# A change to a kernel

A Trainium2 kernel in raw Bass. Each change is traced through the code before it is run; then its result is given, and at the end why.

## The inputs

From the reference program:

~~~python
D_MODEL = 1024
BATCH = 1
SEQ = 512
DEPTH = 2
HEAD_DIM_ATTN = 64
N_HEADS_SB = 8
N_HEADS_DIL = 8
WIDTH_SB = N_HEADS_SB * HEAD_DIM_ATTN
WIDTH_DIL = N_HEADS_DIL * HEAD_DIM_ATTN
ATTN_WIDTH = WIDTH_SB + WIDTH_DIL
DIL_CONFIGS = ((128, 1), (512, 4), (2048, 16))
Q_BLOCK = 128
NUM_BUCKETS = 32
MAX_DISTANCE = 2048
N_HEADS_MLSTM = 8
HEAD_DIM_MLSTM = D_MODEL // N_HEADS_MLSTM
MLSTM_WIDTH = N_HEADS_MLSTM * HEAD_DIM_MLSTM
MLSTM_CHUNK = 128
CONV_WIDTH = 4
FORGET_BIAS_LO = 3.0
FORGET_BIAS_HI = 6.0
D_FF = 2816
N_EVEN = (DEPTH + 1) // 2
N_ODD = DEPTH // 2
EPS = 1e-6
RMS_EPS = 1e-6
LN_EPS = 1e-5
MIX_WIDTH = D_MODEL
POOL_WIDTH = MIX_WIDTH // 2
POOL_WINDOWS = (2, 4, 8, 16)
POOL_GROUPS = len(POOL_WINDOWS)
POOL_GROUP_DIM = POOL_WIDTH // POOL_GROUPS
SSM_WIDTH = MIX_WIDTH - POOL_WIDTH
SSM_GROUP_DIM = 16
SSM_GROUPS = SSM_WIDTH // SSM_GROUP_DIM
SSM_STATE = 64
DT_MIN = 0.001
DT_MAX = 0.1
CONV_CHANNELS = D_MODEL
CONV_KERNEL = 31
N_EVEN_2 = (DEPTH + 1) // 2
def setup_inputs(seed=0):
    out = dict(first_inputs(seed))
    for name, value in second_inputs(seed + 1).items():
        if name != "x":
            out[name + "_2"] = value
    return out
def setup_inputs(seed=0):
    import zlib
    import numpy as np
    out = dict(_drawn_inputs(seed))
    spreads = {}
    factors = {'mlstm_head_g': 21.919,
     'even_norm_2': 3.741,
     'pool_scale_2': 7.115,
     'ssm_log_dt_2': 41.688,
     'ssm_a_re_2': 64.0,
     'ssm_a_im_2': 37.752,
     'ssm_b_re_2': 55.376,
     'ssm_b_im_2': 50.432,
     'ssm_c_re_2': 54.648,
     'ssm_c_im_2': 51.72,
     'odd_norm_2': 4.361,
     'conv_b_2': 22.722,
     'conv_ln_g_2': 18.569,
     'conv_ln_b_2': 51.012}
    for name, (base, spread) in spreads.items():
        noise = np.random.default_rng([zlib.crc32(name.encode()), seed]).standard_normal(out[name].shape)
        drawn = base * np.exp(spread * noise) if base else spread * noise
        out[name] = jnp.asarray(drawn.astype(out[name].dtype))
    for name, factor in factors.items():
        out[name] = (out[name] * factor).astype(out[name].dtype)
    return out
~~~

## The kernel

This version passes the check below. Parts that the changes do not touch are left out, as marked.

~~~python
from contextlib import ExitStack
import numpy as np
import concourse.bass as bass
from concourse import mybir
F32 = mybir.dt.float32
F32R = mybir.dt.float32r
ALU = mybir.AluOpType
ACT = mybir.ActivationFunctionType
AX = mybir.AxisListType
P = 128
T = 512
D = 1024
KD = D // P
FF = 2816
KF = FF // P
DN = (8, 8, 6)
NB_BUCKETS = 32
RING = 4
SLOT = KD * P
AHEAD = RING - 1
HEADS = 8
EPS_RMS = 1e-6
EPS_LN = 1e-5
CONV_K = 31
PAD = CONV_K - 1
POOL_TAPS = 7
MCONV_K = 4
NSTATE_T = 16
STEP = 4
CH = 2 * 16
NCH = T // STEP
TWO_PI = 6.2831845
ROUND = 12582912.0
NEG = -1e30
STRIP_W = 5 * P
OFF = (0, 512, 896, 1152)
PACKED = 1280
SECTIONS = []
for _name, _kinds in (("ffn0", "f"), ("attn", "a"), ("ffn1", "f"), ("ffn2", "f"), ("mlstm", "m"),
                      ("ffn3", "f"), ("even", "e"), ("odd", "o")):
    SECTIONS += {
        "f": [(_name + ".gu", 2 * KF), (_name + ".dn", len(DN) * KD)],
        "a": [("attn.qk", 16), ("attn.v", 8), ("attn.out", 8)],
        "m": [("mlstm.qk", 16), ("mlstm.v", 8), ("mlstm.o", 8), ("mlstm.out", 8)],
        "e": [("even.in", 16), ("even.glu", 4), ("even.out", 8)],
        "o": [("odd.in", 24), ("odd.out", 8)],
    }[_kinds]
BLK, TILE = {}, {}
_b = _t = 0
for _name, _n in SECTIONS:
    BLK[_name], TILE[_name] = _b, _t
    _b += _n
    _t += KD if _name.endswith(("dn", "glu")) else _n
NBLK = dict(SECTIONS)
BLOCKS = _b
SPLIT = {}
_c = 0
for _name, _n in (("ffn0", 8), ("attn", 8), ("ffn1", 8), ("ffn2", 8), ("mlstm", 8), ("ffn3", 8), ("even", 8),
                  ("glu", 4), ("even.y", 8), ("odd", 8), ("odd.y", 8), ("final", 8)):
    SPLIT[_name] = _c
    _c += _n
TNO = {}
_c = 0
for _name, _n in SPLIT.items():
    TNO[_name] = _c
    _c += 0 if _name.startswith("ffn") else 4 if _name == "glu" else 8
POSTS = ["ffn0", "attn", "ffn1", "ffn2", "mlstm", "ffn3"]
FOLLOWS = {"ffn0": "attn", "attn": "ffn1", "ffn1": "ffn2", "ffn2": "mlstm", "mlstm": "ffn3", "ffn3": "even"}
EVENT = {"ffn0.pre": 0, "odd.pre": 2 * len(POSTS) + 1, "final": 2 * len(POSTS) + 2}
for _i, _name in enumerate(POSTS):
    EVENT[_name + ".post"] = 2 * _i + 1
    EVENT[FOLLOWS[_name] + ".pre"] = 2 * _i + 2
ADDED = {"ffn0.pre": 0, "odd.pre": 7 + 18 * len(POSTS), "final": 13 + 18 * len(POSTS)}
for _i, _name in enumerate(POSTS):
    ADDED[_name] = 7 + 18 * _i
VEC = {}
_c = 0
for _name, _n in (("norm_g", 96), ("even_norm", 8), ("odd_norm", 8), ("final_norm", 8), ("pool_scale", 4),
                  ("ssm_d", 4), ("conv_b", 8), ("ln_g", 8), ("ln_b", 8), ("head_g", 8), ("conv_w", 31 * 8),
                  ("mconv_w", 4 * 16), ("log_dt", 16), ("a_re", 16), ("a_im", 16), ("b_i", 1), ("b_f", 1)):
    VEC[_name] = _c
    _c += _n
NVEC = _c
GCOL = {"ffn0.pre": 0, "ffn0.post": 8, "attn.pre": 16, "attn.post": 24, "ffn1.pre": 32, "ffn1.post": 40,
        "ffn2.pre": 48, "ffn2.post": 56, "mlstm.pre": 64, "mlstm.post": 72, "ffn3.pre": 80, "ffn3.post": 88,
        "even.pre": VEC["even_norm"], "odd.pre": VEC["odd_norm"], "final": VEC["final_norm"]}
C_ID, C_TRI, C_ONE, C_INV = 0, P, 2 * P, 3 * P
NCONST = C_INV + 64
def skewed(scratch):
    w = HEADS * STRIP_W
    return bass.AP(tensor=scratch.tensor, offset=scratch.offset + w + P - 1,
                   ap=[[w - 1, P], [STRIP_W, HEADS], [1, T]])
def build(nc, x_in, weights, vecs, consts, rel_bias, buckets, w_gates, pool_w, bst, cst, scratch, turn, out):
    ctx = ExitStack()
    with ctx:
        def sem(name):
            return ctx.enter_context(nc.semaphore(name))
        def chunks(ap, n=None):
            return ap.rearrange("p (a n) -> p a n", n=n or T)
        def at(buf, i):
            return buf[:, bass.ds(i, 1), :].rearrange("p a n -> p (a n)")
        base = (nc.sbuf_base + 31) // 32 * 32
        X, XH, XL, HF, MIX = 0, 4096, 8192, 12288, 16384
        RAW = MIX + 24576
        WH = RAW + RING * SLOT
        REST = WH + RING * SLOT
        def place(name, col, cols, dtype=F32):
            return nc.alloc_sbuf_tensor_at(name + "_sb", [P, cols], dtype, offset=base + 4 * col)
        x = chunks(place("x", X, 4096)[:, :])
        xh = chunks(place("xh", XH, 4096, F32R)[:, :])
        xl = chunks(place("xl", XL, 4096, F32R)[:, :])
        xs = place("xs", XH, 8192)
        xh_f = xh.bitcast(F32)
        sq = chunks(xs[:, 0:4096])
        hf_f = place("hf", HF, 4096)
        hf = chunks(hf_f[:, :])
        mix = place("mix", MIX, 24576)
        hh = chunks(place("hh", MIX, KF * T, F32R)[:, :])
        hl = chunks(place("hl", MIX + KF * T, KF * T, F32R)[:, :])
        raw = chunks(place("raw", RAW, RING * SLOT)[:, :], SLOT)
        wh = chunks(place("wh", WH, RING * SLOT, F32R)[:, :], SLOT)
        wl = chunks(place("wl", RAW, RING * SLOT, F32R)[:, :], SLOT)
        wh_f, hh_f = wh.bitcast(F32), hh.bitcast(F32)
        rest = [REST]
        def sb(name, cols):
            rest[0] += cols
            return place(name, rest[0] - cols, cols)
        cst_sb = sb("consts", NCONST)
        vec = sb("vecs", (NVEC + 7) // 8 * 8)[:, 0:NVEC]
        rstd = sb("rstd", T)
        std = sb("std", T)
        acc = sb("acc", T)
        small = sb("small", 320)
        wg = sb("wg", KD * 2 * HEADS)
        pw = sb("pw", T)
        gain = sb("gain", 17 * NSTATE_T)
        def region0(start, n):
            return mix[:, start:start + n]
        sg = hf[:, 0:2, :]
        ht = hf[:, 2:4, :]
        ident = cst_sb[:, C_ID:C_ID + P]
        negtri = cst_sb[:, C_TRI:C_TRI + P]
        ones = cst_sb[:, C_ONE:C_ONE + P]
        negones = sb("negones", P)
        eps = sb("eps", 8)
        inv_d = sb("inv_d", 8)[:, 0:1]
        cols = sb("cols", 32)
        spare_cols = sb("spare_cols", 40)
        spare_next = [0]
        def unused():
            spare_next[0] += 1
            return spare_cols[:, spare_next[0] - 1:spare_next[0]]
        x_sq, root, rate_post, rate_pre, both = (cols[:, 4 * j:4 * j + 4] for j in range(5))
        diag_post, diag_pre = std, acc
        gauge = chunks(xs[:, :])
        gauge_mix = chunks(region0(0, 16 * T))
        gauge0 = chunks(region0(0, 8 * T))
        def region(start, n):
            return mix[:, start:start + n]
        qkT = chunks(region(0, 16 * T))
        va = chunks(region(8192, 4 * T))
        vd = chunks(region(10240, 4 * T))
        strip = chunks(region(12288, HEADS * T))
        mqk = chunks(region(0, 16 * T))
        mv = region(8192, 4 * D).rearrange("p (a n) -> p a n", n=D)
        sigo = chunks(region(12288, KD * T))
        uin = chunks(region(0, 8 * T))
        zin = chunks(region(4096, 8 * T))
        cos_f, sin_f, dec_f = (region(8192 + NSTATE_T * NCH * j, NSTATE_T * NCH) for j in range(3))
        ut_f = region(14336, NSTATE_T * NCH)
        lag_f = [region(16384 + 2048 * q, 2048) for q in range(2)]
        toep_f = region(20480, 2048)
        y_hi = chunks(place("y_hi", MIX + 10240, 4 * T, F32R)[:, :])
        y_lo = chunks(place("y_lo", MIX + 12288, 4 * T, F32R)[:, :])
        y_hi_f = y_hi.bitcast(F32)
        gpad = region(0, KD * (T + PAD)).rearrange("p (a n) -> p a n", n=T + PAD)
        cc = chunks(region(4608, KD * T))
        zz = chunks(region(8704, KD * T))
        banks = ctx.enter_context(nc.psum_tensor("banks", [P, 8, T], F32))
        lin = [banks[:, i, :] for i in range(4)]
        ps_n = banks[:, 7, :]
        w_loaded = [sem(f"w_loaded{i}") for i in range(RING)]
        x_loaded = [sem(f"x_loaded{i}") for i in range(KD)]
        cols_summed = sem("cols_summed")
        root_ready = sem("root_ready")
        diag_ready = sem("diag_ready")
        spread = sem("spread")
        line_out = sem("line_out")
        gates_loaded = sem("gates_loaded")
        h_mul = sem("h_mul")
        x_squared = sem("x_squared")
        fresh_ready = sem("fresh_ready")
        blocks_done = sem("blocks_done")
        tiles_freed = sem("tiles_freed")
        gate_act = sem("gate_act")
        in_loaded = sem("in_loaded")
        consts_loaded = sem("consts_loaded")
        squares = sem("squares")
        sumsq_ready = sem("sumsq_ready")
        acc_ready = sem("acc_ready")
        branch_sq = sem("branch_sq")
        gate_scaled = sem("gate_scaled")
        g_mul = sem("g_mul")
        tap_prod = sem("tap_prod")
        tap_sum = sem("tap_sum")
        std_ready = sem("std_ready")
        rstd_ready = sem("rstd_ready")
        xn_ready = sem("xn_ready")
        scaled = sem("scaled")
        x_ready = sem("x_ready")
        prep = sem("prep")
        prep_act = sem("prep_act")
        prep_pe = sem("prep_pe")
        strip_line = sem("strip_line")
        strip_out = sem("strip_out")
        strip_in = sem("strip_in")
        out_done = sem("out_done")
        pool_turn = sem("pool_turn")
        tab = sem("tab")
        tab_sin = sem("tab_sin")
        decay_set = sem("decay_set")
        gain_chain = sem("gain_chain")
        lag_b = sem("lag_b")
        b_kept = sem("b_kept")
        b_turned = sem("b_turned")
        b_taken = sem("b_taken")
        u_out = sem("u_out")
        u_in = sem("u_in")
        s_in = sem("s_in")
        s_step = sem("s_step")
        s_state = sem("s_state")
        lag_c = sem("lag_c")
        k_made = sem("k_made")
        k_taken = sem("k_taken")
        k_moved = sem("k_moved")
        y_made = sem("y_made")
        y_taken = sem("y_taken")
        y_out = sem("y_out")
        y_in = sem("y_in")
        w_hi = sem("w_hi")
        w_split = sem("w_split")
        t_ready = sem("t_ready")
        hi_ready = sem("hi_ready")
        h_hi = sem("h_hi")
        h_lo = sem("h_lo")
        a_oh = sem("a_oh")
        m_hh = sem("m_hh")
        m_out = sem("m_out")
        a_abs = sem("a_abs")
        a_ex = sem("a_ex")
        a_exp = sem("a_exp")
        a_ln = sem("a_ln")
        a_mx = sem("a_mx")
        a_odl = sem("a_odl")
        a_oev = sem("a_oev")
        a_oev2 = sem("a_oev2")
        a_osb = sem("a_osb")
        a_p = sem("a_p")
        a_rc = sem("a_rc")
        a_rl = sem("a_rl")
# ... lines 261 to 316 left out
        def g_of(name, c):
            col = GCOL[name] + c
            return vec[:, col:col + 1]
# ... lines 320 to 332 left out
        def first_high(act, b):
            act.wait_ge(w_loaded[b], 16)
            act.activation(wh[:, b, :], raw[:, b, :], ACT.Copy).then_inc(w_hi, 1)
        def first_low(eng, b):
            eng.wait_ge(w_hi, b + 1)
            eng.tensor_tensor(wl[:, b, :], raw[:, b, :], wh_f[:, b, :], ALU.subtract).then_inc(w_split, 1)
# ... lines 339 to 358 left out
        NMX, LSUM, RL = 288, 296, 304
        def col(c, n=16):
            return small[:, c:c + n]
# ... lines 362 to 365 left out
        LB = NB_BUCKETS + 1
# ... lines 367 to 400 left out
        def link(dve, ins):
            chain[0] += 1
            ins.then_inc(prep, 1)
            dve.wait_ge(prep, chain[0])
        def prep_vector(dve):
# ... lines 406 to 408 left out
            dve.memset(eps[:, 1:2], EPS_LN)
            dve.memset(negones[:, :], -1.0).then_inc(tiles_freed, FREE0)
            dve.memset(unused(), 0.0).then_inc(h_lo, 2)
            dve.memset(unused(), 0.0).then_inc(h_mul, 2)
# ... lines 413 to 421 left out
        def halve_vector(dve):
            for c in (8, 40, 56, 88):
                dve.tensor_scalar(vec[:, c:c + 8], vec[:, c:c + 8], 0.5, None, ALU.mult).then_inc(halved, 1)
# ... lines 425 to 480 left out
        def zcols(kb):
            return (banks[:, 0, :], banks[:, 1, 0:384], banks[:, 2, 0:256], banks[:, 2, 256:384])[kb]
        def packed(buf, kb):
            return buf[:, OFF[kb]:OFF[kb] + T - P * kb]
        def two(buf):
            return buf[:, 0:T], buf[:, T:PACKED].rearrange("p (a n) -> p a n", a=2)
# ... lines 487 to 512 left out
        def attention_tensor(pe):
            with pe.Fori(0, 4) as i:
                for e in range(2):
                    rows = slice(64 * e, 64 * e + 64)
                    u = 2 * i + e
                    def scores(qb):
                        pe.wait_ge(a_sadd, 4 * u + qb + 1)
                        pe.matmul(banks[:, 3 + qb % 2, 0:P * (qb + 1)], qdp[rows, P * qb:P * (qb + 1)],
                                  kdp[rows, 0:P * (qb + 1)], start=True, stop=True).then_inc(a_s, 1)
                    def turn(qb):
                        pe.wait_ge(a_p, 4 * u + qb + 1)
                        pe.wait_ge(a_tc, 4 * u + qb + 1)
                        for kb in range(qb + 1):
                            last = pe.transpose(banks[:, 5, P * kb:P * (kb + 1)],
                                                ssb[qb % 2][:, P * kb:P * (kb + 1)], ident)
                        last.then_inc(a_t, 1)
                    if e == 0:
                        pe.wait_ge(a_staged, i + 1)
                    pe.wait_ge(a_w, u + 1)
                    for kb in range(4):
                        last = pe.matmul(zcols(kb), kp[rows, P * kb:P * (kb + 1)], qp[rows, P * kb:T],
                                         start=(kb != 3), stop=False, skip_group_check=True)
                    last.then_inc(a_z, 1)
                    scores(0)
                    scores(1)
                    pe.wait_ge(a_sp, u + 1)
                    for kb in range(4):
                        dst = zcols(kb)
                        last = pe.matmul(dst, negtri, packed(sp_[e], kb), start=False, stop=(kb == 3),
                                         skip_group_check=True)
                        for later in range(kb + 1, 4):
                            last = pe.matmul(dst[:, P * (later - kb):T - P * kb], negones[:, :],
                                             packed(sp_[e], later), start=False, stop=True,
                                             skip_group_check=True)
                    last.then_inc(a_rc, 1)
                    turn(0)
                    scores(2)
                    turn(1)
                    scores(3)
                    turn(2)
                    pe.wait_ge(a_wm, u + 1)
                    pe.wait_ge(a_vst, i + 1)
                    if e == 0:
                        pe.wait_ge(a_oev, i + 1)
                    for kb in range(4):
                        last = pe.matmul(banks[rows, 6, P * kb:T], vp[:, P * kb + 64 * e:P * kb + 64 * e + 64],
                                         packed(wk[e], kb), start=(kb == 0), stop=(kb == 3),
                                         skip_group_check=True)
                    last.then_inc(a_osb, 1)
                    turn(3)
                    pe.wait_ge(a_tc, 4 * u + 5)
                    if e == 0:
                        pe.wait_ge(a_oev2, i + 1)
                    for kb in range(4):
                        last = pe.matmul(banks[rows, 7, P * kb:T], vdp[:, P * kb + 64 * e:P * kb + 64 * e + 64],
                                         packed(pT[e], kb), start=(kb == 0), stop=(kb == 3),
                                         skip_group_check=True)
                    last.then_inc(a_odl, 1)
            pe.wait_ge(a_oev, 5)
            pe.wait_ge(a_oev2, 5)
# ... lines 573 to 778 left out
            def link(ins):
                chain[0] += 1
                ins.then_inc(g_chain, 1)
                dve.wait_ge(g_chain, chain[0])
# ... lines 783 to 843 left out
        def mlstm_pool(pool):
# ... lines 845 to 848 left out
            with pool.Fori(0, 4) as i:
                for e in range(2):
                    u = 2 * i + e
                    pool.wait_ge(m_hid, u + 1)
                    pool.tensor_copy(ms_sel[e], ident[0:HEADS, bass.ds(u, 1)].to_broadcast([HEADS, P]))
                    pool.tensor_copy(ms_c[e].unsqueeze(2), ccols[:, :, bass.ds(u, 1)])
                    pool.tensor_copy(ms_g[e], vec[:, bass.ds(u + VEC["head_g"], 1)]).then_inc(m_staged, 1)
                for e in range(2):
# ... lines 857 to 878 left out
        GAIN_B, GAIN_C, DECAY = (0, 4 * NSTATE_T), (8 * NSTATE_T, 12 * NSTATE_T), 16 * NSTATE_T
        def by_tile(buf, n=NCH):
            return buf.rearrange("p (t n) -> p t n", n=n)
        def by_lag(buf):
            return buf.rearrange("p (t k c) -> p t k c", t=NSTATE_T, k=STEP)
        def tile_of(buf, n):
            return buf[:, NCH * n:NCH * (n + 1)]
# ... lines 886 to 888 left out
            def link(ins):
                made[0] += 1
                ins.then_inc(gain_chain, 1)
                dve.wait_ge(gain_chain, made[0])
            def lag_gain(at_, k):
                return gain[:, at_:at_ + STEP * NSTATE_T].rearrange("p (t k) -> p t k", k=STEP)[:, :, k]
# ... lines 895 to 914 left out
        def lagged_vector(dve, signal, dst, gains, src, tmp, second, n=0):
            def g(which):
                a = gains[which]
                return (gain[:, a:a + STEP * NSTATE_T].rearrange("p (t k) -> p t k", k=STEP).unsqueeze(3)
                        .to_broadcast([P, NSTATE_T, STEP, CH]))
            def v(which):
                return (src[which].rearrange("p (t c) -> p t c", c=CH).unsqueeze(2)
                        .to_broadcast([P, NSTATE_T, STEP, CH]))
            tt = dve.tensor_tensor
            tt(by_lag(dst[0]), g(0), v(0), ALU.mult).then_inc(signal, 1)
# ... lines 925 to 932 left out
        def tables_vector(dve):
            ts, tt = dve.tensor_scalar, dve.tensor_tensor
            dve.wait_ge(iota_ready, 1)
            shape = [P, NSTATE_T, NCH]
            tt(by_tile(sin_f), iota_t.unsqueeze(1).to_broadcast(shape), col(PHI).unsqueeze(2).to_broadcast(shape),
               ALU.mult).then_inc(tab, 1)
            dve.wait_ge(tab, 1)
# ... lines 940 to 946 left out
        def tables_scalar(act):
            act.wait_ge(tab, 5)
            act.activation(sin_f, sin_f, ACT.Sin, scale=TWO_PI)
            act.activation(cos_f, cos_f, ACT.Sin, scale=TWO_PI).then_inc(tab_sin, 1)
        def even_in_tensor(pe, first_three):
            name = "even.in"
            def dense(m):
                pe.wait_ge(w_split, BLK[name] + m + 1)
                if m >= 4:
                    pe.wait_ge(tiles_freed, FREE0 + TILE[name] + m - 3)
                block_mm(pe, lin[m % 4], m % 4, xh, xl)
# ... lines 958 to 1026 left out
        def even_tensor(pe):
            for g in range(4):
                pe.wait_ge(e_pool, g + 1)
                pe.wait_ge(y_taken, 4)
                if g >= 2:
                    pe.wait_ge(t_ready, TNO["even.y"] + g - 1)
                pe.matmul(banks[:, 4 + g % 2, :], pw[:, P * g:P * (g + 1)], r_pool[g], start=True,
                          stop=True).then_inc(e_pm, 1)
            pe.wait_ge(xn_ready, SPLIT["glu"] + 4)
            pe.wait_ge(tiles_freed, FREE0 + TILE["even.glu"])
            for b in range(4):
                pe.wait_ge(w_split, BLK["even.glu"] + b + 1)
                if b >= 2:
                    pe.wait_ge(tiles_freed, FREE0 + TILE["even.glu"] + 2 * b - 2)
                for vg in range(2):
                    for k in range(4):
                        last = product3(pe, lin[2 * (b % 2) + vg], b, 4 * vg + k, y_hi[:, k, :], y_lo[:, k, :],
                                        k == 0, k == 3)
                last.then_inc(blocks_done, 1)
# ... lines 1046 to 1197 left out
        def even_load(pool):
            for dst, src in ((b_raw[0], bst[0]), (b_raw[1], bst[1]), (c_raw[0], cst[0]), (c_raw[1], cst[1])):
                pool.dma_start(dst, src).then_inc(e_loaded, 16)
            pool.iota(iota_t, [[STEP, NCH]], base=0, channel_multiplier=0,
                      allow_small_or_imprecise_dtypes=True).then_inc(iota_ready, 1)
        def even_pool(pool):
            for s in range(1, 4):
                low_part(pool, "even.in", s)
            pool.memset(toep_f, 0.0)
            pool.tensor_copy(by_tile(dec_f), gain[:, DECAY:DECAY + NSTATE_T].unsqueeze(2)
                             .to_broadcast([P, NSTATE_T, NCH])).then_inc(decay_set, 1)
            pool.wait_ge(decay_set, 1)
            pool.memset(by_tile(dec_f)[:, :, 0:1], 0.0).then_inc(decay_set, 1)
# ... lines 1211 to 1231 left out
                act.dma_start(by_tile(y_back)[CH * j:CH * (j + 1), :, :],
                              turn[1, :, NCH * j:NCH * (j + 1)].rearrange("(bl c) n -> c bl n", c=CH)
                              ).then_inc(y_in, 16)
        sig_o = chunks(region(12800, KD * T))
        mean = region(16896, T)
        tap_acc = sig_o
        taps = [region(17408 + T * j, T) for j in range(POOL_TAPS)]
        def odd_tensor(pe):
            for c in range(KD):
                pe.wait_ge(o_conv, c + 3)
                last = pe.matmul(banks[:, 6, :], ones, cc[:, c, :], start=(c == 0), stop=(c == KD - 1))
            last.then_inc(o_sum, 1)
            sumsq_of(pe, squares, 0)
        def odd_scalar(act):
            act.wait_ge(o_v, 1)
            def gate_and_taps(i):
                for s in range(2):
                    if s or not isinstance(i, int):
                        high_part(act, "odd.in", 2 * s, 4 * i)
                    high_part(act, "odd.in", 2 * s + 1, 4 * i)
                    act.wait_ge(blocks_done, BLK["odd.in"] + 2 * s + 2 + 4 * i)
                    g = gpad[:, bass.ds(2 * i + s, 1), PAD:PAD + T].rearrange("p a n -> p (a n)")
                    act.activation(g, lin[2 * s], ACT.Copy)
                    act.activation(at(sig_o, 2 * i + s), lin[2 * s + 1], ACT.Sigmoid).then_inc(tiles_freed, 2)
                    act.wait_ge(g_mul, 2 * i + s + 1)
                    act.wait_ge(tap_sum, POOL_TAPS * (2 * i + s) + 1)
                    for j in range(POOL_TAPS):
                        tap = CONV_K - POOL_TAPS + j
                        g = gpad[:, bass.ds(2 * i + s, 1), tap:tap + T].rearrange("p a n -> p (a n)")
                        w = vec[:, bass.ds(2 * CONV_K * i + (VEC["conv_w"] + CONV_K * s + tap), 1)]
                        act.activation(taps[j], g, ACT.Copy, scale=w).then_inc(tap_prod, 1)
            gate_and_taps(0)
            with act.Fori(1, 4) as i:
                gate_and_taps(i)
            with act.Fori(0, 2) as i:
                for m in range(4):
                    high_part(act, "odd.in", m, 4 * i + 16)
                    act.wait_ge(blocks_done, BLK["odd.in"] + 17 + m + 4 * i)
                    act.activation(at(zz, 4 * i + m), lin[m], ACT.Silu).then_inc(tiles_freed, 1)
            for c in range(KD):
                act.wait_ge(o_cen, c + 2)
                act.activation(sq[:, c, :], cc[:, c, :], ACT.Square).then_inc(squares, 1)
            take_std(act, "odd.ln")
            for c in range(KD):
                act.wait_ge(o_n, c + 1)
                b = VEC["ln_b"] + c
                act.activation(cc[:, c, :], cc[:, c, :], ACT.Silu, bias=vec[:, b:b + 1]).then_inc(o_s, 1)
            split_high(act, "odd.y")
            for s in range(NBLK["odd.out"]):
                high_part(act, "odd.out", s % 4, s - s % 4)
        def odd_vector(dve):
            ts, tt, stt = dve.tensor_scalar, dve.tensor_tensor, dve.scalar_tensor_tensor
            dve.memset(gpad[:, :, 0:PAD], 0.0).then_inc(o_v, 1)
            dve.memset(mean[:, 0:8], 0.0).then_inc(o_conv, 2)
            dve.wait_ge(o_v, 1)
            cw = VEC["conv_w"]
            with dve.Fori(0, 4) as i:
                own = CONV_K - POOL_TAPS
                gs = [gpad[:, bass.ds(2 * i + s, 1), :].rearrange("p a n -> p (a n)") for s in range(2)]
                cs_ = [banks[:, 4 + s, :] for s in range(2)]
                for tap in range(own):
                    for s in range(2):
                        w = vec[:, bass.ds(2 * CONV_K * i + (cw + CONV_K * s + tap), 1)]
                        if tap == 0:
                            dve.wait_ge(g_mul, 2 * i + s + 1)
                            dve.wait_ge(o_conv, 2 * i + s + 1)
                            ts(cs_[s], gs[s][:, 0:T], w, vec[:, bass.ds(2 * i + (VEC["conv_b"] + s), 1)],
                               ALU.mult, ALU.add).then_inc(o_v, 1)
                        else:
                            dve.wait_ge(o_v, 2 * own * i + 2 * (tap - 1) + s + 2)
                            stt(cs_[s], gs[s][:, tap:tap + T], w, cs_[s], ALU.mult, ALU.add).then_inc(o_v, 1)
                for s in range(2):
                    dve.wait_ge(o_v, 2 * own * i + 2 * (own - 1) + s + 2)
                    dve.wait_ge(tap_sum, POOL_TAPS * (2 * i + s + 1) + 1)
                    tt(at(cc, 2 * i + s), cs_[s], at(tap_acc, 2 * i + s), ALU.add).then_inc(o_conv, 1)
            dve.wait_ge(o_sum, 1)
            ts(mean, banks[:, 6, :], 1.0 / D, None, ALU.mult).then_inc(o_cen, 1)
            dve.wait_ge(o_cen, 1)
            for c in range(KD):
                tt(cc[:, c, :], cc[:, c, :], mean, ALU.subtract).then_inc(o_cen, 1)
            norm_stats(dve, "odd.ln")
            for c in range(KD):
                b = VEC["ln_g"] + c
                stt(cc[:, c, :], cc[:, c, :], vec[:, b:b + 1], rstd[:, :], ALU.mult, ALU.mult).then_inc(o_n, 1)
            for c in range(KD):
                dve.wait_ge(o_s, c + 1)
                tt(hf[:, c, :], cc[:, c, :], zz[:, c, :], ALU.mult).then_inc(t_ready, 1)
            residual(dve, "odd.out", "final")
        def take_std(act, name):
            act.wait_ge(sumsq_ready, 1)
            act.activation(std[:, :], ps_n, ACT.Sqrt, bias=eps[:, 1:2], scale=1.0 / D).then_inc(std_ready, 1)
        def norm_stats(dve, name):
            dve.wait_ge(std_ready, 1)
            dve.reciprocal(rstd[:, :], std[:, :]).then_inc(rstd_ready, 1)
            dve.wait_ge(rstd_ready, 1)
        def sumsq_of(pe, signal, base, buf=sq):
            for c in range(KD):
                pe.wait_ge(signal, base + c + 1)
                last = pe.matmul(ps_n, ones, buf[:, c, :], start=(c == 0), stop=(c == KD - 1))
            last.then_inc(sumsq_ready, 1)
        sums = [banks[:, 6, 0:4], banks[:, 2, 0:4], banks[:, 2, 4:8]]
        kept = [cols[:, 20:24], cols[:, 24:28]]
        S0, SG, SP = (0, 1), (2, 3), (4, 5)
        TOTAL = (6, 7, 8)
        def col_sum(pe, dst, chunk, first, last):
            for s in range(4):
                mm = pe.matmul(dst[:, s:s + 1], chunk[:, P * s:P * (s + 1)], inv_d, start=(first and s == 0),
                               stop=last, skip_group_check=True)
            return mm
        def spread_rate(pe, event, diag, bank):
            for s in range(4):
                pe.wait_ge(diag_ready, 4 * event + s + 1)
                last = pe.matmul(banks[:, bank, P * s:P * (s + 1)], ones, diag[:, P * s:P * (s + 1)], start=True,
                                 stop=True, skip_group_check=True)
            last.then_inc(spread, 1)
        def branch_tensor(pe, name):
            p = POSTS.index(name)
            buf = gauge if name.startswith("ffn") else gauge_mix
            event = EVENT[name + ".post"]
            pe.wait_ge(acc_ready, ADDED[name] + 18)
            col_sum(pe, sums[0], buf[:, TOTAL[0], :], True, False)
            pe.wait_ge(branch_sq, 24 * p + 22)
            col_sum(pe, sums[0], buf[:, S0[1], :], False, True).then_inc(cols_summed, 1)
            col_sum(pe, sums[1], buf[:, TOTAL[1], :], True, False)
            col_sum(pe, sums[2], buf[:, TOTAL[2], :], False, False)
            spread_rate(pe, event, diag_post, 7)
            pe.wait_ge(branch_sq, 24 * p + 23)
            col_sum(pe, sums[1], buf[:, SG[1], :], False, True)
            pe.wait_ge(tiles_freed, FREE0 + TILE[name + (".dn" if name.startswith("ffn") else ".out")] + KD)
            col_sum(pe, sums[2], buf[:, SP[1], :], False, True).then_inc(cols_summed, 1)
        def square_tensor(pe, name):
            event = EVENT[name]
            whole = name == "ffn0.pre"
            pe.wait_ge(acc_ready, ADDED[name] + (7 if whole else 6))
            mm = col_sum(pe, sums[0], acc, True, whole)
            if not whole:
                pe.wait_ge(x_squared, 16 if name == "odd.pre" else 24)
                mm = col_sum(pe, sums[0], hf[:, KD - 1, :], False, True)
            mm.then_inc(cols_summed, 1)
        def root_scalar(act, event, src):
            act.activation(root, src, ACT.Sqrt, bias=eps[:, 0:1]).then_inc(root_ready, 1)
        def rate_vector(dve, event, rate, diag):
            dve.wait_ge(root_ready, event + 1)
            link(dve, dve.reciprocal(rate, root))
            for s in range(4):
                dve.tensor_scalar(diag[:, P * s:P * (s + 1)], ident, rate[:, s:s + 1], None,
                                  ALU.mult).then_inc(diag_ready, 1)
        def product3(pe, dst, q, t, in_hi, in_lo, first, last):
            cols = slice(t * P, (t + 1) * P)
            pe.matmul(dst, wh[:, q, cols], in_hi, start=first, stop=False)
            pe.matmul(dst, wl[:, q, cols], in_hi, start=False, stop=False)
            return pe.matmul(dst, wh[:, q, cols], in_lo, start=False, stop=last)
        def block_mm(pe, dst, q, hi, lo, n=KD, k0=0, total=KD):
            for k in range(n):
                last = product3(pe, dst, q, k, hi[:, k0 + k, :], lo[:, k0 + k, :], k0 + k == 0,
                                k0 + k == total - 1)
            last.then_inc(blocks_done, 1)
        block = ctx.enter_context(nc.Block())
        @block.sync
        def _(sp):
            sp.dma_start(vec[:, :], vecs).then_inc(in_loaded, 16)
            def load(i, s):
                sp.dma_start(raw[:, s, :], weights[bass.ds(4 * i + s, 1)].rearrange("b p n -> (b p) n")
                             ).then_inc(w_loaded[s], 16)
            for c in range(KD):
                sp.dma_start(x[:, c, :], x_in[:, c, :]).then_inc(x_loaded[c], 16)
                if c < 3:
                    load(0, c)
            sp.dma_start(cst_sb[:, :], consts).then_inc(consts_loaded, 16)
            load(0, 3)
            def loads(lo, hi):
                if hi // RING > lo // RING:
                    with sp.Fori(lo // RING, hi // RING) as i:
                        for s in range(RING):
                            sp.wait_ge(blocks_done, 4 * i + s - 3)
                            load(i, s)
            def some(blocks):
                for b in blocks:
                    sp.wait_ge(blocks_done, b - 3)
                    load(b // RING, b % RING)
            first = BLK["even.in"]
            loads(RING, first + 8)
            some(range(first + 8, first + 9))
            turn_u(sp)
            some(range(first + 9, first + 12))
            loads(first + 12, BLOCKS)
            for c in range(KD):
                sp.wait_ge(t_ready, TNO["final"] + c + 1)
                sp.dma_start(out[:, c, :], hf[:, c, :]).then_inc(out_done, 16)
            sp.wait_ge(out_done, 16 * KD)
        @block.tensor
        def _(pe):
            def first_three(name, key):
                pe.wait_ge(tiles_freed, FREE0 + TILE[name])
                for k in range(KD):
                    pe.wait_ge(hi_ready, SPLIT[key] + k + 1)
                    for s in range(3):
                        if k == 0:
                            pe.wait_ge(w_split, BLK[name] + s + 1)
                        tile = slice(k * P, (k + 1) * P)
                        pe.matmul(lin[s], wh[:, s, tile], xh[:, k, :], start=(k == 0), stop=False)
                        pe.matmul(lin[s], wl[:, s, tile], xh[:, k, :], start=False, stop=False)
                    pe.wait_ge(xn_ready, SPLIT[key] + k + 1)
                    for s in range(3):
                        tile = slice(k * P, (k + 1) * P)
                        last = pe.matmul(lin[s], wh[:, s, tile], xl[:, k, :], start=False, stop=(k == KD - 1))
                        if k == KD - 1:
                            last.then_inc(blocks_done, 1)
            def linear(name, key=None, amid=None):
                if key:
                    first_three(name, key)
                    if amid:
                        amid(pe)
                    pe.wait_ge(w_split, BLK[name] + 4)
                    block_mm(pe, lin[3], 3, xh, xl)
                with pe.Fori(1 if key else 0, NBLK[name] // 4) as i:
                    for s in range(4):
                        pe.wait_ge(w_split, BLK[name] + s + 1 + 4 * i)
                        pe.wait_ge(tiles_freed, FREE0 + TILE[name] + 4 * i + s - 3)
                        block_mm(pe, lin[s], s, xh, xl)
            def token_major(name):
                for half in range(2):
                    pe.wait_ge(tiles_freed, FREE0 + TILE[name] + 4 * half)
                    for b in range(4):
                        pe.wait_ge(w_split, BLK[name] + 4 * half + b + 1)
                        for kk in range(2):
                            k = 2 * b + kk
                            cols = slice(kk * T, (kk + 1) * T)
                            for t in range(4):
                                tok = slice(t * P, (t + 1) * P)
                                pe.matmul(lin[t], xh[:, k, tok], wh[:, b, cols], start=(k == 0), stop=False)
                                pe.matmul(lin[t], xh[:, k, tok], wl[:, b, cols], start=False, stop=False)
                                last = pe.matmul(lin[t], xl[:, k, tok], wh[:, b, cols], start=False,
                                                 stop=(k == 7))
                        last.then_inc(blocks_done, 1)
            def ffn(name, idx):
                gu, dn_ = name + ".gu", name + ".dn"
                first_three(gu, name)
                if idx == 0:
                    pe.wait_ge(consts_loaded, 16)
                    square_tensor(pe, "ffn0.pre")
                spread_rate(pe, EVENT[name + ".pre"], diag_pre, 6)
                pe.wait_ge(w_split, BLK[gu] + 4)
                block_mm(pe, lin[3], 3, xh, xl)
                if idx == 0:
                    strip_tensor(pe)
                with pe.Fori(1, KF // 2) as i:
                    for s in range(4):
                        pe.wait_ge(w_split, BLK[gu] + s + 1 + 4 * i)
                        if s % 2 == 0:
                            pe.wait_ge(tiles_freed, FREE0 + TILE[gu] + 4 * i + s - 2)
                        block_mm(pe, lin[s], s, xh, xl)
                pe.wait_ge(h_lo, 2 + KF * idx + 16)
                with pe.Fori(0, 2) as i:
                    for m in range(4):
                        pe.wait_ge(tiles_freed, FREE0 + TILE[dn_] + 4 * i + m - 3)
                        k0 = 0
                        for j, n in enumerate(DN):
                            pe.wait_ge(w_split, BLK[dn_] + 3 * m + j + 1 + 12 * i)
                            if j == 2 and m == 0:
                                pe.wait_ge(h_lo, 2 + KF * (idx + 1))
                            block_mm(pe, lin[m], (3 * m + j) % 4, hh, hl, n=n, k0=k0, total=KF)
                            k0 += n
                branch_tensor(pe, name)
            ffn("ffn0", 0)
            spread_rate(pe, EVENT["attn.pre"], diag_pre, 6)
            linear("attn.qk", "attn")
            token_major("attn.v")
            attention_tensor(pe)
            pe.wait_ge(tiles_freed, FREE0 + TILE["attn.out"])
            linear("attn.out")
            branch_tensor(pe, "attn")
            ffn("ffn1", 1)
            ffn("ffn2", 2)
            spread_rate(pe, EVENT["mlstm.pre"], diag_pre, 6)
            linear("mlstm.qk", "mlstm", gates_tensor)
            token_major("mlstm.v")
            pe.wait_ge(tiles_freed, FREE0 + TILE["mlstm.o"])
            linear("mlstm.o")
            mlstm_tensor(pe)
            linear("mlstm.out")
            branch_tensor(pe, "mlstm")
            ffn("ffn3", 3)
            spread_rate(pe, EVENT["even.pre"], diag_pre, 6)
            even_in_tensor(pe, first_three)
            even_tensor(pe)
            linear("even.out", "even.y")
            square_tensor(pe, "odd.pre")
            spread_rate(pe, EVENT["odd.pre"], diag_post, 7)
            linear("odd.in", "odd")
            odd_tensor(pe)
            linear("odd.out", "odd.y")
            square_tensor(pe, "final")
            spread_rate(pe, EVENT["final"], diag_post, 7)
        @block.scalar
        def _(act):
            def branch_out(name):
                p = POSTS.index(name)
                per = NBLK[name + ".dn" if name.startswith("ffn") else name + ".out"] // KD
                section = name + (".dn" if per > 1 else ".out")
                buf = gauge if per > 1 else gauge_mix
                act.activation(unused(), inv_d, ACT.Sqrt)
                if p == 0:
                    act.wait_ge(halved, 4)
                for m in range(KD):
                    for j in range(per):
                        b = per * m + j
                        high_part(act, section, b % 4, b - b % 4)
                    act.wait_ge(blocks_done, BLK[section] + per * (m + 1))
                    if m >= 2:
                        act.wait_ge(acc_ready, ADDED[name] + 3 * max(1, m - 2))
                    g = g_of(name + ".post", m)
                    act.activation(buf[:, S0[m % 2], :], lin[m % 4], ACT.Square).then_inc(branch_sq, 1)
                    act.activation(buf[:, SG[m % 2], :], lin[m % 4], ACT.Square, scale=g).then_inc(branch_sq, 1)
                    act.activation(hf[:, m, :], lin[m % 4], ACT.Copy, scale=g).then_inc(branch_sq, 1)
                act.wait_ge(cols_summed, EVENT[name + ".post"] + 1)
                root_scalar(act, EVENT[name + ".post"], sums[0])
                if not FOLLOWS[name].startswith("ffn"):
                    act.wait_ge(fresh_ready, p + 2)
                    root_scalar(act, EVENT[name + ".post"] + 1, x_sq)
            def split_x(name):
                event = EVENT[name + ".pre"]
                if event:
                    act.wait_ge(cols_summed, event + 1)
                for c in range(KD):
                    if name == "ffn0":
                        act.wait_ge(x_loaded[c], 16)
                        if c == 0:
                            act.wait_ge(in_loaded, 16)
                    else:
                        act.wait_ge(x_ready, 8 * (event // 2 - 1) + c + 1)
                    g = g_of(name + ".pre", c)
                    act.activation(hf[:, c, :], x[:, c, :], ACT.Copy, scale=g)
                    act.activation(xh[:, c, :], x[:, c, :], ACT.Copy, scale=g).then_inc(hi_ready, 1)
                    if name == "ffn0" and c < 3:
                        first_high(act, c)
                    if c == 4:
                        high_part(act, name + ".gu", 0)
                        if event:
                            act.wait_ge(fresh_ready, event // 2 + 1)
                            root_scalar(act, event, x_sq)
            def square_x(n, section):
                act.activation(unused(), inv_d, ACT.Sqrt)
                for c in range(KD):
                    act.wait_ge(tiles_freed, FREE0 + TILE[section] + c + 1)
                    act.activation(hf[:, c, :], x[:, c, :], ACT.Square).then_inc(x_squared, 1)
            def ffn(name, idx):
                gu = name + ".gu"
                def silu(i, s):
                    act.wait_ge(gate_scaled, KF * idx + 2 * i + s + 1)
                    act.activation(sg[:, s, :], sg[:, s, :], ACT.Silu).then_inc(gate_act, 1)
                def hidden_high(i, s):
                    act.wait_ge(h_mul, KF * idx + 2 * i + s + 3)
                    act.activation(at(hh, 2 * i + s), ht[:, s, :], ACT.Copy).then_inc(h_hi, 1)
                if idx == 0:
                    for c in range(KD):
                        act.activation(gauge0[:, c, :], x[:, c, :], ACT.Square).then_inc(x_squared, 1)
                    act.wait_ge(fresh_ready, 1)
                    root_scalar(act, 0, x_sq)
                    strip_scalar(act)
                    credits_scalar(act)
                silu(0, 0)
                high_part(act, gu, 1)
                hidden_high(0, 0)
                high_part(act, gu, 2)
                silu(0, 1)
                high_part(act, gu, 3)
                hidden_high(0, 1)
                with act.Fori(1, KF // 2) as i:
                    for s in range(2):
                        high_part(act, gu, 2 * s, 4 * i)
                        silu(i, s)
                        high_part(act, gu, 2 * s + 1, 4 * i)
                        hidden_high(i, s)
                if idx == 0:
                    strip_copies(act)
                    rates_scalar(act)
                branch_out(name)
            act.dma_start(bk[0:LB, :], buckets).then_inc(strip_line, 16)
            act.dma_start(rb[0:NB_BUCKETS, :], rel_bias).then_inc(strip_line, 16)
            act.dma_start(wg[:, :], w_gates).then_inc(gates_loaded, 16)
            act.dma_start(pw[:, :], pool_w).then_inc(gates_loaded, 16)
            split_x("ffn0")
            ffn("ffn0", 0)
            split_high(act, "attn", "attn.qk")
            attention_in_scalar(act)
            attention_scalar(act)
            branch_out("attn")
            split_x("ffn1")
            ffn("ffn1", 1)
            split_x("ffn2")
            ffn("ffn2", 2)
            split_high(act, "mlstm", "mlstm.qk")
            mlstm_scalar(act)
            branch_out("mlstm")
            split_x("ffn3")
            ffn("ffn3", 3)
            split_high(act, "even", "even.in")
            even_scalar(act)
            square_x(0, "even.out")
# ... lines 1632 to 1670 left out
                def move(c):
                    if c >= 2:
                        dve.wait_ge(x_ready, scale_x + c - 1)
                    dve.tensor_tensor(shift(c), hf[:, c, :], banks[:, 7, :], ALU.mult).then_inc(scaled, 1)
                def add(c):
                    dve.wait_ge(scaled, scale_x + c + 1)
                    dve.tensor_tensor(x[:, c, :], x[:, c, :], shift(c), ALU.add).then_inc(x_ready, 1)
                def norm(c):
                    dve.wait_ge(x_ready, scale_x + c + 1)
                    dve.scalar_tensor_tensor(hf[:, c, :], x[:, c, :], g_of(nxt + ".pre", c), banks[:, 6, :],
                                             ALU.mult, ALU.mult).then_inc(t_ready, 1)
# ... lines 1682 to 1715 left out
            def ffn(name, idx):
                gu = name + ".gu"
                event = EVENT[name + ".pre"]
                if idx == 0:
                    for c in range(1, KD):
                        add_square(dve, "ffn0.pre", c)
                    dve.wait_ge(cols_summed, 1)
                    dve.tensor_copy(x_sq, sums[0]).then_inc(fresh_ready, 1)
                    rate_vector(dve, 0, rate_pre, diag_pre)
                    credits_vector(dve)
                dve.wait_ge(spread, event + 1)
                link(dve, dve.tensor_copy(rstd[:, :], banks[:, 6, :]))
                with dve.Fori(0, KF // 2) as i:
                    for s in range(2):
                        n = 2 * i + (KF * idx + s)
                        dve.wait_ge(blocks_done, BLK[gu] + 4 * i + 2 * s + 1)
                        dve.wait_ge(h_mul, n + 1)
                        dve.tensor_tensor(sg[:, s, :], lin[2 * s], rstd[:, :], ALU.mult).then_inc(gate_scaled, 1)
                        dve.wait_ge(blocks_done, BLK[gu] + 4 * i + 2 * s + 2)
                        dve.wait_ge(h_lo, n + 1)
                        dve.tensor_tensor(ht[:, s, :], lin[2 * s + 1], rstd[:, :], ALU.mult).then_inc(tiles_freed, 2)
                        dve.wait_ge(gate_act, n + 1)
                        dve.wait_ge(tiles_freed, FREE0 + TILE[gu] + 4 * i + 2 * s + 2)
                        dve.tensor_tensor(ht[:, s, :], ht[:, s, :], sg[:, s, :], ALU.mult).then_inc(h_mul, 1)
                if idx == 0:
                    halve_vector(dve)
                    rates_vector(dve)
                    dve.wait_ge(halved, 4)
                if idx == 3:
                    gains_vector(dve)
                post(name)
# ... lines 1747 to 1765 left out
            def ffn(name, idx):
                gu = name + ".gu"
                def hidden_low(i, s):
                    pool.wait_ge(h_hi, KF * idx + 2 * i + s + 1)
                    pool.sem_inc(pool_turn, 1)
                    pool.tensor_tensor(at(hl, 2 * i + s), ht[:, s, :], at(hh_f, 2 * i + s),
                                       ALU.subtract).then_inc(h_lo, 1)
                if idx == 0:
                    pool.wait_ge(w_split, 3)
                split_low(pool, name, section=gu)
                low_part(pool, gu, 1)
                hidden_low(0, 0)
                low_part(pool, gu, 2)
                low_part(pool, gu, 3)
                hidden_low(0, 1)
                with pool.Fori(1, KF // 2) as i:
                    for s in range(2):
                        low_part(pool, gu, 2 * s, 4 * i)
                        low_part(pool, gu, 2 * s + 1, 4 * i)
                        hidden_low(i, s)
                low_parts(pool, name + ".dn")
# ... lines 1787 to 1803 left out
            def gated(i, s):
                pool.wait_ge(tiles_freed, FREE0 + TILE["odd.in"] + 4 * i + 2 * s + 2)
                pool.sem_inc(pool_turn, 1)
                g = gpad[:, bass.ds(2 * i + s, 1), PAD:PAD + T].rearrange("p a n -> p (a n)")
                pool.tensor_tensor(g, g, at(sig_o, 2 * i + s), ALU.mult).then_inc(g_mul, 1)
# ... lines 1809 to 1831 left out
def bucket(d):
    if d < 16:
        return d
    return min(16 + int(np.log(d / 16) / np.log(2048 / 16) * 16), NB_BUCKETS - 1)
# ... lines 1836 to 1852 left out
def kernel(**inputs):
# ... lines 1854 to 1856 left out
    def blocks(w):
        k, n = w.shape
        return w.reshape(k // P, P, n // P, P).transpose(2, 1, 0, 3).reshape(n // P, P, k)
    def row_blocks(w):
        return w.reshape(4, 2, P, T).transpose(0, 2, 1, 3).reshape(4, P, 2 * T)
    def pairs(u, v):
        return np.stack([u, v], 1).reshape(-1, *u.shape[1:])
    def ffn(layer, j):
        w8.append(pairs(blocks(a["ffn_w_gate"][layer, j]), blocks(a["ffn_w_up"][layer, j])))
        down = np.zeros((KD, P, len(DN) * SLOT), np.float32)
        down[:, :, 0:FF] = blocks(a["ffn_w_down"][layer, j])
        w8.append(down.reshape(KD, P, len(DN), SLOT).transpose(0, 2, 1, 3).reshape(-1, P, SLOT))
# ... lines 1869 to 1898 left out
    def per_channel(v):
        return v.reshape(-1, P).T
    def per_state(v):
        return np.broadcast_to(v.reshape(32, -1), (32, 64)).reshape(NSTATE_T, P).T
# ... lines 1903 to 1931 left out
    args = [nc.dram_tensor(k, v.shape, F32, kind="ExternalInput").ap() for k, v in arrays.items()]
    scratch = nc.dram_tensor("scratch", (P + 1, HEADS * STRIP_W), F32, kind="Internal").ap()
    turn = nc.dram_tensor("turn", (2, T, T), F32, kind="Internal").ap()
    out = nc.dram_tensor("out", (P, KD, T), F32, kind="ExternalOutput").ap()
# ... lines 1936 to 1939 left out
~~~

## The check

Each version is built for the chip and then run in the instruction-level simulator with its race detector on. The run must end, and the outputs must be finite and agree with the reference within bounds. A version can fail by a data race, a semaphore race, a deadlock, NaN or inf, wrong values, a read of memory that it has not written, or a refusal by the build. The simulator fills memory that was never written with NaN and refuses most reads of bytes that still belong to an earlier tile.

## Change 1, to the kernel above

~~~diff
--- before.py
+++ after.py
@@ -142,6 +142,7 @@
         negtri = cst_sb[:, C_TRI:C_TRI + P]
         ones = cst_sb[:, C_ONE:C_ONE + P]
         negones = sb("negones", P)
+        still = negones[:, :].bitcast(F32R)
         eps = sb("eps", 8)
         inv_d = sb("inv_d", 8)[:, 0:1]
         cols = sb("cols", 32)
@@ -1344,6 +1345,10 @@
                 last = pe.matmul(banks[:, bank, P * s:P * (s + 1)], ones, diag[:, P * s:P * (s + 1)], start=True,
                                  stop=True, skip_group_check=True)
             last.then_inc(spread, 1)
+        def keep_busy(pe, n):
+            for _ in range(n):
+                pe.matmul(lin[0], still, still.unsqueeze(1).to_broadcast([P, 4, P]), start=True,
+                          stop=True)
         def branch_tensor(pe, name):
             p = POSTS.index(name)
             buf = gauge if name.startswith("ffn") else gauge_mix
@@ -1352,13 +1357,19 @@
             col_sum(pe, sums[0], buf[:, TOTAL[0], :], True, False)
             pe.wait_ge(branch_sq, 24 * p + 22)
             col_sum(pe, sums[0], buf[:, S0[1], :], False, True).then_inc(cols_summed, 1)
+            keep_busy(pe, 1)
             col_sum(pe, sums[1], buf[:, TOTAL[1], :], True, False)
+            keep_busy(pe, 2)
             col_sum(pe, sums[2], buf[:, TOTAL[2], :], False, False)
+            keep_busy(pe, 3)
             spread_rate(pe, event, diag_post, 7)
+            keep_busy(pe, 2)
             pe.wait_ge(branch_sq, 24 * p + 23)
             col_sum(pe, sums[1], buf[:, SG[1], :], False, True)
             pe.wait_ge(tiles_freed, FREE0 + TILE[name + (".dn" if name.startswith("ffn") else ".out")] + KD)
+            keep_busy(pe, 1)
             col_sum(pe, sums[2], buf[:, SP[1], :], False, True).then_inc(cols_summed, 1)
+            keep_busy(pe, 8)
         def square_tensor(pe, name):
             event = EVENT[name]
             whole = name == "ffn0.pre"
@@ -1494,7 +1505,9 @@
                             k0 += n
                 branch_tensor(pe, name)
             ffn("ffn0", 0)
+            keep_busy(pe, 8)
             spread_rate(pe, EVENT["attn.pre"], diag_pre, 6)
+            keep_busy(pe, 6)
             linear("attn.qk", "attn")
             token_major("attn.v")
             attention_tensor(pe)
@@ -1503,7 +1516,9 @@
             branch_tensor(pe, "attn")
             ffn("ffn1", 1)
             ffn("ffn2", 2)
+            keep_busy(pe, 8)
             spread_rate(pe, EVENT["mlstm.pre"], diag_pre, 6)
+            keep_busy(pe, 6)
             linear("mlstm.qk", "mlstm", gates_tensor)
             token_major("mlstm.v")
             pe.wait_ge(tiles_freed, FREE0 + TILE["mlstm.o"])
@@ -1512,7 +1527,9 @@
             linear("mlstm.out")
             branch_tensor(pe, "mlstm")
             ffn("ffn3", 3)
+            keep_busy(pe, 8)
             spread_rate(pe, EVENT["even.pre"], diag_pre, 6)
+            keep_busy(pe, 6)
             even_in_tensor(pe, first_three)
             even_tensor(pe)
             linear("even.out", "even.y")
~~~

### Trace

1. The diff, hunk by hunk.
   - Hunk 1 adds `still = negones[:, :].bitcast(F32R)`, a second view of the 128-column SBUF tensor `negones`.
   - Hunk 2 defines `keep_busy(pe, n)`: n matmuls into `lin[0]`, which is PSUM bank 0, 512 columns, `start=True, stop=True`. The stationary operand is `still`, and the moving operand is `still` broadcast to [128, 4, 128]. No semaphore is touched.
   - Hunk 3 puts 1, 2, 3, 2, 1 and 8 such matmuls into `branch_tensor`, between column sums in banks 6 and 2 and a spread in bank 7.
   - Hunks 4 to 6 put 8 before and 6 after the `spread_rate` of `attn.pre`, `mlstm.pre` and `even.pre` (bank 6).

2. Do earlier readers of bank 0 finish before the first filler in `branch_tensor`? The tiles of a branch use `lin[m % 4]`, so bank 0 holds m = 0 and then m = 4. ScalarE makes three reads per m, each with `.then_inc(branch_sq, 1)`, so the reads of m = 4 are increments 13, 14 and 15. The first filler comes after `pe.wait_ge(branch_sq, 24 * p + 22)`, the first read of m = 7. For p = 0 the values are 15 against 22, and for p = 5 they are 135 against 142. ScalarE is strict FIFO and the count covers those increments, so its side is ordered.

3. VectorE also reads the branch tiles, in `post`, whose body is left out. The printed wait is `pe.wait_ge(acc_ready, ADDED[name] + 18)`, placed before all fillers. The branch adds 18, and ScalarE's own reuse wait is `ADDED[name] + 3 * max(1, m - 2)`, which indicates three additions per tile from m = 1 on; 18 then covers m = 6. The original code already writes bank 2 (the tile of m = 6) after these same waits, and bank 0 holds an older tile, m = 4. The exact VectorE reads cannot be listed, but the printed counts put m = 4 two tiles behind what is awaited.

4. Is an open accumulation group destroyed? `sums[1]` and `sums[2]` stay open in bank 2, columns 0:4 and 4:8, across the fillers, and `sums[0]` lies in bank 6. The Trainium skill's PSUM page says that a first matmul clears bits in its own 2 KiB bank over the quadrants written. The filler writes exactly bank 0: 4 × 128 fp32 = 2048 bytes. The bits of banks 2, 6 and 7 remain.

5. The filler before `col_sum(pe, sums[2], ..., False, True)` follows the wait on `tiles_freed`, and the trailing 8 follow a column sum in bank 2. VectorE may read banks 2, 6 and 7 for rates and moves. None of these is bank 0, so no bank pair appears.

6. Can a filler overwrite the next product? After ffn0, TensorE runs 8 fillers, the bank 6 spread, 6 fillers, then `first_three("attn.qk", "attn")`, whose first write to `lin[0]` has `start=True`. Matmuls complete in program order, so the filler data is replaced. Its consumers await `blocks_done`, which no filler increments. In the middle case, after ffn2, `first_three("mlstm.qk", ...)` does the same; in the last case, after ffn3, `even_in_tensor` receives `first_three`. Part of that function is left out, but its printed `dense(m)` uses the same banks under `tiles_freed`.

7. Strip work in ffn0 could leave a reader of bank 0. `strip_copies(act)` and `rates_scalar(act)` are issued by ScalarE before `branch_out`, hence before `branch_sq` reaches 22. Their destinations are left out, but their queue position closes the ScalarE side as far as they are compute.

8. Are the bytes of `negones` initialised before the first filler? `dve.memset(negones[:, :], -1.0).then_inc(tiles_freed, FREE0)` writes all 128 columns. TensorE has waited for `tiles_freed` of at least `FREE0` in the first `first_three`. Nothing printed overwrites the tensor. All values are -1, so each filler result is a sum of 128 ones, 128.0: finite and exact.

9. Shapes and sizes: the stationary operand is 128 × 128, the moving one 128 × (4 × 128) = 512 columns, and the output 512 columns in one bank, within the limit. The moving view is three-dimensional while `lin[0]` is flat. The element counts agree, and dim 0 remains the partition. A zero step on a read is an ordinary broadcast. The bitcast keeps 4-byte elements and alignment.

10. The dtype of the operand remains. Which F32R matmul operands exist in the printed code, and who writes them? `wh[:, b, :]` is written by `act.activation(wh[...], raw[...], ACT.Copy)` with an F32R output. `wl` is written by `tensor_tensor(wl[...])`, also F32R, over the same bytes as the F32 tensor `raw`. `xh` is written by an F32R copy; `xl`, `hh`, `hl`, `y_hi` and `y_lo` are likewise placed or written as F32R. The printed bitcasts go only from F32R to F32, for reads by the subtraction. Matmuls on data written as plain F32 (`ones`, `negones`, `diag`) use F32 operands.

11. `still` breaks that pattern. Its only printed writer is the memset through `negones`, placed as F32 by `sb`, so the producer's output dtype is F32, while TensorE now reads those bytes as F32R for both operands. No instruction produces rounded F32R data under that name. The value -1.0 needs no rounding, so a simulator result would be unaffected; a dtype check of producer against consumer in the build looks at dtypes, not values. The Trainium skill does not say whether such a check exists. The separate F32R placements and writes are consistent with one, so this remains a material possibility, not a proof.

12. Semaphore totals stay as they were: no filler has `then_inc`, and no wait was moved. No cycle can arise, because fillers depend only on TensorE's own order.

13. Weighing. Bank 0 is idle at each filler by `branch_sq` 22 and `acc_ready` 18, its contents are replaced by a `start=True` product, and counts and groups are intact. The one unclosed place is the F32R view of bytes produced as F32, used as both matmul operands. It would be met in the build, before any run. The forecast is a refusal by the build over that operand, with a pass as the close alternative if the build does not check how F32R inputs are produced.

Verdict before the run: the build refuses it (chance of passing: 43 in 100).

### Result

The version passed the check. It also gave the right result on a Trainium2 chip.

## Why change 1 passed

A near version read memory that it had not written, or went out of bounds:

~~~text
RuntimeError: Attempt to read data for sbuf tensor still_sb_70 (id: 27) accessed memory that's potentially conflicting with
  - negones_sb_69 (line 108, 
~~~

From that version to this one:

~~~diff
--- before.py
+++ after.py
@@ -142,7 +142,6 @@
         negtri = cst_sb[:, C_TRI:C_TRI + P]
         ones = cst_sb[:, C_ONE:C_ONE + P]
-        negones_col = rest[0]
         negones = sb("negones", P)
-        still = place("still", negones_col, P, F32R)
+        still = negones[:, :].bitcast(F32R)
         eps = sb("eps", 8)
         inv_d = sb("inv_d", 8)[:, 0:1]
@@ -1349,5 +1348,5 @@
         def keep_busy(pe, n):
             for _ in range(n):
-                pe.matmul(lin[0], still[:, :], still[:, :].unsqueeze(1).to_broadcast([P, 4, P]), start=True,
+                pe.matmul(lin[0], still, still.unsqueeze(1).to_broadcast([P, 4, P]), start=True,
                           stop=True)
         def branch_tensor(pe, name):
~~~

The change was most likely to break at `still`, which names bytes that an instruction writes through `negones`. The only printed writer is `dve.memset(negones[:, :], -1.0).then_inc(tiles_freed, FREE0)`. With `still = negones[:, :].bitcast(F32R)`, the matmuls read the same tensor `negones` under another dtype, so the memset counts as their producer. `first_three` waits for at least `FREE0` on `tiles_freed` before any filler.

The near version used `place("still", negones_col, P, F32R)`, a second tensor at the same address. Nothing writes under that name, and its message names a read of `still_sb_70` that conflicts with `negones_sb_69`. The rule comes from the check's statement and that message.

Other aliased pairs in the passing kernel, such as `raw` and `wl`, differ: `wl` is written under its own name by `eng.tensor_tensor(wl[:, b, :], ...)` before it is read.

The PSUM side also holds. Bank 0's last ScalarE reads in a branch are `branch_sq` increments 13 to 15, and the first filler follows the wait for 22. The filler's `start=True` clears bits only in bank 0 on trn2, as the Trainium skill's PSUM page states, so the open sums in bank 2 survive, and so does `sums[0]` in bank 6, which is already finished at the first filler. The next product in bank 0 begins with `start=(k == 0)`. No filler signals a semaphore.

The trace in hindsight. What step 11 feared did not come about for this memset, and step 13 rested the forecast on it: "a dtype check of producer against consumer in the build looks at dtypes, not values". Such a check was assumed from the kernel's habit of writing `wh`, `xh` and `hh` as F32R; no printed line or skill page states it, and the build accepted the F32 memset read as F32R. The habit has another visible reason: those tensors hold high and low parts that need F32R output, whereas -1.0 needs no rounding, as the step itself noted.

Step 8 had the deciding fact, that the memset writes all 128 columns, but did not say that a bitcast keeps the tensor's identity while `place` would not. The kernel already reads through such views in `wh_f, hh_f = wh.bitcast(F32), hh.bitcast(F32)`.

Step 6 counts only the 8 fillers after the `ffn0` call: `branch_tensor` inside that call also ends with `keep_busy(pe, 8)`, so 16 fillers in a row precede the `attn.pre` spread. The conclusion there is unchanged.

To carry over. When a change reads existing SBUF bytes under a new dtype, check whether the new name is a `bitcast` of the tensor that was written or a second tensor placed at its address; in this check the second needs its own write before most reads. A pattern of dtypes in the code is no proof of a build check.
